# A change to a kernel

A Trainium2 kernel in raw Bass. Each change is traced through the code before it is run; then its result is given, and at the end why.

## The inputs

From the reference program:

~~~python
D_MODEL = 1024
BATCH = 1
SEQ = 512
DEPTH = 2
DEC_BATCH = 8
DEC_SEQ = 1
PAST_LEN = 1024
PAGE_SIZE = 128
HEAD_DIM = 64
A_HEADS = 4
A_KV_HEADS = 2
IDX_HEADS = 4
IDX_DIM = 64
TOPK_MAX = 256
B_HEADS = 4
C_HEADS = 4
D_HEADS = 4
D_GROUPS = 2
D_STATE = 128
D_CONV = 4
D_FF = 2816
FFN_CONV = 3
N_BRANCH = 4
ROPE_THETA = 10000.0
Q_BLOCK = 128
CHUNK = 128
EPS = 1e-6
NEG = -1e30
A_Q = A_HEADS * HEAD_DIM
A_KV = A_KV_HEADS * HEAD_DIM
A_IQ = IDX_HEADS * IDX_DIM
B_W = B_HEADS * HEAD_DIM
C_W = C_HEADS * HEAD_DIM
D_W = D_HEADS * HEAD_DIM
D_BC = D_GROUPS * D_STATE
D_CONV_CH = D_W + 2 * D_BC
IN_SPLITS = (A_Q, A_KV, A_KV, A_IQ, IDX_DIM, IDX_HEADS, B_W, B_W, B_W, C_W, C_W, C_W, C_HEADS, C_HEADS, C_W, D_W, D_CONV_CH, D_HEADS, N_BRANCH * D_MODEL)
IN_W = sum(IN_SPLITS)
kernel_name = 'hybrid_dsa_stickbreak_mlstm_ssd_convffn_step'
f32 = jnp.float32
~~~

The reference program's inputs, by name, type and shape:

~~~text
x_prompt: float32 [1, 512, 1024]
x_sample: float32 [8, 1, 1024]
cache_a_k: float32 [2, 80, 128, 2, 64]
cache_a_v: float32 [2, 80, 128, 2, 64]
cache_a_kidx: float32 [2, 80, 128, 64]
cache_b_k: float32 [2, 80, 128, 4, 64]
cache_b_v: float32 [2, 80, 128, 4, 64]
state_c_C: float32 [2, 8, 4, 64, 64]
state_c_n: float32 [2, 8, 4, 64]
state_c_m: float32 [2, 8, 4]
state_d_conv: float32 [2, 8, 3, 768]
state_d_ssm: float32 [2, 8, 4, 64, 128]
state_ffn_conv: float32 [2, 8, 2, 5632]
page_table: int32 [8, 8]
norm_mix_pre: float32 [2, 1024]
norm_mix_post: float32 [2, 1024]
w_in: float32 [2, 1024, 7760]
c_b_i: float32 [2, 4]
c_b_f: float32 [2, 4]
c_norm: float32 [2, 256]
d_conv_w: float32 [2, 4, 768]
d_conv_b: float32 [2, 768]
d_dt_bias: float32 [2, 4]
d_A_log: float32 [2, 4]
d_D: float32 [2, 4]
d_norm: float32 [2, 256]
w_br_a: float32 [2, 256, 1024]
w_br_b: float32 [2, 256, 1024]
w_br_c: float32 [2, 256, 1024]
w_br_d: float32 [2, 256, 1024]
w_out: float32 [2, 1024, 1024]
norm_ffn_pre: float32 [2, 1024]
norm_ffn_post: float32 [2, 1024]
ffn_up: float32 [2, 1024, 5632]
ffn_conv_w: float32 [2, 3, 5632]
ffn_conv_b: float32 [2, 5632]
ffn_down: float32 [2, 2816, 1024]
~~~

## The kernel

This version passes the check below. Parts that the changes do not touch are left out, as marked.

~~~python
import concourse.bass as bass
from concourse import mybir
from contextlib import ExitStack
L = 2
NPR = 512
NSM = 8
TOK = NPR + NSM
HALF = TOK // 2
DM = 1024
KD = DM // 128
DFF = 2816
JF = DFF // 128
NT = NPR // 128
PAGES = 8
PAST = 1024
POOL = 80
HD = 64
TOPK_P = 128
TOPK_S = 256
RING = 4
SLOT = 8 * 128
NEG = -1e30
TAKEN = -3e38
EPS = 1e-6
AQ, AK, AV, IQ, SM, BQ, BK, BV, CQ, CK, CV, CO, DZ, XX, XB, XC = (
    0, 2, 3, 4, 6, 7, 9, 11, 13, 15, 17, 19, 21, 23, 25, 27)
NPROJ = 29
IKD = 29
NF = 31
MERGED = 23
T_SM, T_AV, T_BV, T_CK, T_CV, T_XX, T_XB = -1, 0, 1, 3, 5, 7, 9
TO_TM = [(SM, T_SM), (AV, T_AV), (BV, T_BV), (BV + 1, T_BV + 1), (CK, T_CK), (CK + 1, T_CK + 1),
         (CV, T_CV), (CV + 1, T_CV + 1), (XX, T_XX), (XX + 1, T_XX + 1), (XB, T_XB), (XB + 1, T_XB + 1)]
V_NPRE, V_NPOST, V_FPRE, V_FPOST, V_CN, V_DN, V_DCW, V_DCB = 0, 8, 16, 24, 32, 34, 36, 60
V_FCW, V_FCB, V_D, V_BI, V_BFD, V_AL, V_SBI, V_SBF, V_SBD, V_SAL = 66, 198, 242, 244, 248, 256, 260, 262, 264, 266
NV = 268
S_N, S_M, S_DC, S_FC = 0, 16, 32, 176
NST = 880
C_ID, C_ONE, C_TRI, C_NTRI, C_NONE, C_PERM, C_DUP1, C_DUP2, C_BLK = (128 * i for i in range(9))
C_SEL = 1152
C_SELP = C_SEL + 512
C_SELS = C_SEL
C_AIW = C_SELP + 256
C_EM = C_AIW + 32
C_EB = C_EM + 8
C_SGN = C_EB + 32
C_EPS = C_SGN + 8
C_COS = C_EPS + 1
C_SIN = C_COS + TOK
NC_ = C_SIN + TOK
OFF = [0, 512, 896, 1152]
TRI_W = 1280
K_REC, V_REC = 512, 384
UPS = PAGES // 2
NU = NSM * UPS
NSPLIT = NPROJ + 32 + 8 + 44 + 22
S_OUT, S_UP, S_DOWN = NPROJ + 32, NPROJ + 40, NPROJ + 84
HI_OF = [15, 16, 17, 18, 19, 20, 9, 10]
K_ORDER = [16, 17, 18, 19, 20] + list(range(16)) + [21]
DOWN_END = [(JF * d + JF - 1) // 8 for d in range(KD)]
CUT = 12
class Signal:
    def __init__(self, sem, per):
        self.sem, self.per, self.n = sem, per, 0
    def nth(self, l, k):
        return self.sem, l * self.per + k + 1
    def all(self, l):
        return self.sem, (l + 1) * self.per
def trunk_kernel(nc, x_in, pages, consts, vecs, states, c_state, d_state, k_c, v_c,
                 w_proj, w_gate, w_br, w_out, w_up, w_down,
                 y_out, ka_o, va_o, ki_o, kb_o, vb_o, pc_o, pn_o, pm_o, dconv_o, dconv_s_o, pssm_o,
# ... lines 72 to 74 left out
    ALU = mybir.AluOpType
    ACT = mybir.ActivationFunctionType
    AX = mybir.AxisListType.X
    ctx = ExitStack()
    with ctx:
        def sb(name, shape, dt=f32):
            return ctx.enter_context(nc.sbuf_tensor(name, shape, dt))
        signals = []
        def sig(name, per):
            s = Signal(ctx.enter_context(nc.semaphore(name)), per)
            signals.append((name, s))
            return s
        X = sb("X", [128, KD, TOK])
        XH = sb("XH", [128, KD, TOK], f32r)
        RB = sb("RB", [128, TOK])
        with nc.sbuf_tensor("FR", [128, NF, TOK], f32r) as FR:
            pass
        F = sb("F", [128, NF, TOK])
        with nc.sbuf_tensor("TM", [128, 11, NT, 128], f32) as TM:
            pass
        WH = sb("WH", [128, 2, SLOT], f32r)
        WL = sb("WL", [128, 2, SLOT], f32r)
        T = sb("T", [128, 11 * NT * 128 - 4 * SLOT])
        R = sb("R", [128, RING, SLOT])
        S = sb("S", [128, 5, TOK])
        with nc.sbuf_tensor("B1", [128, TRI_W], f32) as B1, nc.sbuf_tensor("B2", [128, TRI_W], f32) as B2, \
                nc.sbuf_tensor("B3", [128, TRI_W], f32) as B3:
            pass
        XL = sb("XL", [128, KD, TOK], f32r)
        K = sb("K", [128, NC_])
        V = sb("V", [128, L, NV])
        ST = sb("ST", [128, NST])
        CS = sb("CS", [128, 2, NSM, HD])
        HS = sb("HS", [128, 2, NSM, 128])
        PT = sb("PT", [1, NSM * PAGES], mybir.dt.int32)
        DO = sb("DO", [128, 6, 11])
        FO = sb("FO", [128, 2 * JF, 10])
        RT = sb("RT", [128, NT, 96])
        SMT = sb("SMT", [128, NT, 64])
        NEGA = sb("NEGA", [128, 8])
        SROW = sb("SROW", [128, 512])
        MR = sb("MR", [4, 512])
        ML = sb("ML", [4, 1])
        U4 = sb("U4", [128, 2, NT])
        VU = S[:, 4, 0:512].rearrange("p (v t d) -> p v t d", v=2, t=NT)
        PST = sb("PST", [128, 386])
        M8 = sb("M8", [128, 8])
        MX = sb("MX", [128, 16])
        QI = sb("QI", [64, NSM, 32])
        QA = sb("QA", [128, NSM, 32])
        QB = sb("QB", [128, 2, NSM, 32])
        IWW = sb("IWW", [32, 8])
        DG = sb("DG", [64, 32])
        PA = QB[:, :, :, :].rearrange("p c b h -> p (c b h)")
        SF = S[:, 0:2, :].rearrange("p a t -> p (a t)")
        STM = S[0:8, 2:4, 0:512].rearrange("p a (c d) -> p a c d", d=128)
        SS = sb("SS", [128, 24, 16])
        OS = sb("OS", [128, 32])
        PS = ctx.enter_context(nc.psum_tensor("PS", [128, 8, 512], f32))
        def kc(col, n=128, p0=0, p1=128):
            return K[p0:p1, col:col + n]
        def pair(b):
            return PS[:, b:b + 2, 0:HALF]
        def halves(ap):
            return ap.rearrange("p (a t) -> p a t", a=2)
        def bblock(i, first=0):
            bank, col = ((4, 0), (5, 0), (6, 0), (6, 256))[i]
            return PS[:, bank, col + first:col + NPR - 128 * i]
        PTR = (B3[:, 512:1024], S[:, 4, 0:512])
        ident = kc(C_ID)
# ... lines 145 to 147 left out
        pt_loaded = sig("page_table_loaded", 0)
        st_loaded = sig("states_loaded", 3 * 16)
        slot_full = [sig(f"slot{i}_full", 0) for i in range(RING)]
        tile_used = sig("tile_used", NPROJ + 2 * NU + 40 + 8 + 44 + 22)
        xt_ready = sig("normalised_ready", 16)
        xh_ready = sig("leading_part_ready", 16)
        xl_first = sig("first_chunks_rest_part_ready_again", 4)
        xl_again = sig("rest_part_ready_again", 4)
        w_hi = sig("weight_leading_part_ready", NSPLIT)
        w_lo = sig("weight_rest_part_ready", NSPLIT)
        mg_hi = sig("merged_leading_part_ready", KD)
        mg_lo = sig("merged_rest_part_ready", KD)
        hd_hi = sig("hidden_leading_part_ready", 2 * KD)
        hd_lo = sig("hidden_rest_part_ready", 2 * KD)
        sq_ready = sig("squares_ready", 32)
        sq_added = sig("squares_added", 16)
        sq_summed = sig("squares_summed_by_pe", 16)
        sum_ready = sig("sum_of_squares_ready", 2)
        root_ready = sig("root_ready", 4)
        norm_out = sig("norm_applied", 32)
        proj_out = sig("projection_copied", NPROJ)
        scaled = sig("queries_keys_scaled", 2)
        perm_done = sig("rotated_halves_ready", 7)
# ... lines 171 to 175 left out
        xbc_ready = sig("conv_activated", 6)
        tm_done = sig("transposed", 12)
        tm_ready = sig("token_major_ready", 12)
        sm_v = sig("gate_inputs_ready", 1)
        sm_ln = sig("gate_logs_ready", 2)
# ... lines 181 to 236 left out
        sx_sel = sig("sample_selection_ready", 1)
        sx_bc = sig("sample_selection_broadcast", 1)
# ... lines 239 to 245 left out
        sa_max = sig("sample_a_max", 1)
        sa_exp = sig("sample_a_exp", 1)
# ... lines 248 to 274 left out
        N_STORES = {0: 0}
# ... lines 276 to 279 left out
        FIRST = {"K": CUT, "V": NPROJ + NU, "gate": NPROJ + 2 * NU, "out": NPROJ + 2 * NU + 40,
                 "up": NPROJ + 2 * NU + 48, "down": NPROJ + 2 * NU + 92}
        full_at, at = [], [0] * RING
        for l in range(L):
            for n in range(tiles_per):
                cache = CUT <= n < CUT + NU or FIRST["V"] <= n < FIRST["gate"]
                at[(l * tiles_per + n) % RING] += 32 if cache else 16
                full_at.append(at[(l * tiles_per + n) % RING])
        def slot(l, n):
            return R[:, (l * tiles_per + n) % RING, :]
        def proj(c):
            return c if c < CUT else c + NU
        def tile_done(l, n):
            return tile_used.nth(l, n)
        SPLIT = ([proj(c) for c in range(NPROJ)] + [FIRST["gate"] + 5 * (q // 4) + q % 4 for q in range(32)]
                 + [FIRST["out"] + d for d in range(KD)] + [FIRST["up"] + j for j in range(2 * JF)]
                 + [FIRST["down"] + t for t in range(JF)])
        split_no = {n: m for m, n in enumerate(SPLIT)}
        def half(l, m):
            return (l * NSPLIT + m) % 2
        def full(l, n):
            m = l * tiles_per + n
            return slot_full[m % RING].sem, full_at[m]
        def by_act(u):
            return u >= RING and u % 2 == 1
        def cached(eng, l, n, u, rec, src):
            eng.wait_ge(tile_used.sem, l * tiles_per + n - RING + 1)
            for j in range(2):
                pg = eng.value_load(PT[0:1, 2 * u + j:2 * u + j + 1], min_val=0, max_val=POOL - 1)
                eng.dma_start(slot(l, n)[:, rec * j:rec * (j + 1)],
                              src[l, bass.ds(pg, 1)].rearrange("o p c -> (o p) c")).then_inc(full(l, n)[0], 16)
        block = ctx.enter_context(nc.Block())
        @block.sync
        def _(sp):
            sp.dma_start(PT[:, :], pages).then_inc(pt_loaded.sem, 16)
            for dst, src in ((X[:, :, :], x_in), (K[:, :], consts), (V[:, :, :], vecs)):
                sp.dma_start(dst, src).then_inc(loaded.sem, 16)
            sp.wait_ge(pt_loaded.sem, 16)
            def room(l, n):
                m = l * tiles_per + n
                if m >= RING:
                    sp.wait_ge(tile_used.sem, m - RING + 1)
            def tile(l, n, src, width):
                room(l, n)
                sp.dma_start(slot(l, n)[:, 0:width], src).then_inc(full(l, n)[0], 16)
            for l in range(L):
                if l:
# ... lines 327 to 353 left out
        def _(pe):
            pe.wait_ge(loaded.sem, 48)
            mm = nc.tensor.matmul
            def block_split(w, k, hi, lo, bank, first, last):
                for p, x in ((WH, hi), (WH, lo), (WL, hi)):
                    for a in range(2):
                        i = mm(PS[:, bank + a, 0:HALF], p[:, w, k * 128:(k + 1) * 128],
                               x[:, a * HALF:(a + 1) * HALF], start=first and p is WH and x is hi,
                               stop=last and p is WL)
                return i
            def dense_split(l, n, bank, chunk, before=lambda k: None):
                m = split_no[n]
                pe.wait_ge(*w_hi.nth(l, m))
                pe.wait_ge(*w_lo.nth(l, m))
                for k in range(KD):
                    before(k)
                    hi, lo = chunk(k)
                    i = block_split(half(l, m), k, hi, lo, bank, k == 0, k == KD - 1)
                i.then_inc(tile_used.sem, 1)
            def x_parts(k):
                return XH[:, k, :], XL[:, k, :]
            def normed(l, j):
                return lambda k: pe.wait_ge(*norm_out.nth(l, 8 * j + k))
            def norm_sum(l, j):
                pe.wait_ge(*sq_added.nth(l, 8 * (j // 2) + 7))
                for a in range(2):
                    i = mm(PS[:, 4 + a, 0:HALF], kc(C_ONE), S[:, 2, a * HALF:(a + 1) * HALF], start=True, stop=True)
                i.then_inc(sum_ready.sem, 1)
            def norm_sum_chunks(l, j):
                for k in range(KD):
                    pe.wait_ge(*sq_ready.nth(l, 8 * j + k))
                    for a in range(2):
                        i = mm(PS[:, 4 + a, 0:HALF], kc(C_ONE), S[:, k % 2, a * HALF:(a + 1) * HALF],
                               start=k == 0, stop=k == KD - 1)
                    i.then_inc(sq_summed.sem, 1)
            def finish(i, s):
                i.then_inc(s.sem, 1)
            def values(l, t, h):
                q0 = 64 * (h // 2)
                if t and h == 0:
                    pe.wait_ge(*a_out.nth(l, t - 1))
                pe.wait_ge(*at_trc.nth(l, 4 * t + h))
                for j in range(t + 1):
                    ins = mm(PS[q0:q0 + 64, 2, 128 * (h % 2):128 * (h % 2) + 128], TM[:, T_AV, j, q0:q0 + 64],
                             PTR[h % 2][:, 128 * j:128 * j + 128], start=j == 0, stop=j == t)
                finish(ins, at_pv)
# ... lines 400 to 415 left out
            for l in range(L):
                norm_sum_chunks(l, 0)
                def project(c):
                    if c >= 2:
                        pe.wait_ge(*proj_out.nth(l, c - 2))
                    dense_split(l, proj(c), 2 * (c % 2), x_parts, *[normed(l, 0)] * (c == 0))
# ... lines 422 to 442 left out
                for u in range(NU):
# ... lines 444 to 459 left out
                    for c in range(2):
                        ins = mm(PS[64:96, bank, col:col + 256], QB[:, c, b, :], rec[:, 1 + c],
                                 start=st and c == 0, stop=end and c == 1, skip_group_check=True)
                    ins.then_inc(tile_used.sem, 1)
                finish(mm(PS[0:32, 7, 0:8], K[64:68, C_AIW:C_AIW + 32], F[64:68, SM, NPR:TOK],
                          start=True, stop=True), sx_done)
                for c in range(CUT, NPROJ):
                    project(c)
                    if c == CUT:
                        pe.wait_ge(*sb_zc.nth(l, 0))
                        pe.wait_ge(*sx_iw.nth(l, 0))
                        mm(PS[0:8, 4, :], IWW[:, :], SF[0:32, 0:512], start=True, stop=True)
                        mm(PS[0:8, 5, :], IWW[:, :], SF[0:32, 512:1024], start=True, stop=True)
                        finish(mm(PS[0:8, 7, 0:1], IWW[:, :], SF[0:32, 1024:1025], start=True, stop=True), sx_done)
                    elif c == CUT + 1:
                        for j in range(PAGES):
                            ins = nc.tensor.transpose(PS[:, 6, 32 * j:32 * j + 32], SF[64:96, 128 * j:128 * j + 128],
                                                      K[64:96, C_ID + 64:C_ID + 96])
                        finish(ins, sb_zt)
                    elif c == CUT + 4:
                        pe.wait_ge(*sb_sp.nth(l, 0))
                        mm(PS[:, 7, 0:256], kc(C_NTRI), S[:, 2, 0:256], start=True, stop=False)
                        for k in range(1, PAGES):
                            ins = mm(PS[:, 7, 0:256 - 32 * k], kc(C_NONE), S[:, 2, 32 * k:256], start=False,
                                     stop=k == 7)
                        finish(ins, sb_ac)
                pe.wait_ge(*sx_sel.nth(l, 0))
                for bank, lo, hi in ((4, 0, 512), (5, 512, 1024), (7, 1024, 1025)):
                    ins = mm(PS[32:64, bank, 0:hi - lo], K[0:8, C_EB:C_EB + 32], T[0:8, lo:hi],
                             start=True, stop=True)
                finish(ins, sx_bc)
                pe.wait_ge(*sa_p.nth(l, 0))
                for j in range(PAGES):
                    nc.tensor.transpose(PS[:, 4, 32 * j:32 * j + 32], SF[32:64, 128 * j:128 * j + 128],
                                        K[32:64, C_ID + 32:C_ID + 64])
                finish(mm(PS[:, 7, 0:32], K[32:64, C_ONE:C_ONE + 128], DG[32:64, :], start=True, stop=True), sa_tr)
                pe.wait_ge(*sa_trc.nth(l, 0))
                pe.wait_ge(*sa_own.nth(l, 0))
                pe.wait_ge(*rope_done.nth(l, 5))
                for i, (src, dst) in enumerate(TO_TM):
                    if i >= 4:
                        pe.wait_ge(*tm_ready.nth(l, i - 4))
                    pe.wait_ge(*(xbc_ready.nth(l, src - XX) if src >= XX else proj_out.nth(l, src)))
                    if src == CK:
                        pe.wait_ge(*scaled.nth(l, 1))
                    for t in range(NT):
                        ins = nc.tensor.transpose(PS[:, 4 + i % 4, t * 128:(t + 1) * 128],
                                                  F[:, src, t * 128:(t + 1) * 128], ident)
                    finish(ins, tm_done)
                pe.wait_ge(*sm_cin.nth(l, 0))
                pe.wait_ge(*tm_ready.nth(l, 11))
                CIN = SMT[:, :, 16:24]
                mm(PS[:, 4, 0:32], kc(C_TRI), CIN, start=True, stop=False)
                for k in range(1, NT):
                    ins = mm(PS[:, 4, 8 * k:32], kc(C_ONE), SMT[:, 0:NT - k, 16:24], start=False, stop=k == NT - 1)
                finish(ins, sm_cum)
                pe.wait_ge(*sm_rt.nth(l, 0))
                for t in range(NT):
                    ins = nc.tensor.transpose(PS[0:96, 5, t * 128:(t + 1) * 128], RT[:, t, :], ident)
                finish(ins, sm_tr)
                pe.wait_ge(*xbc_ready.nth(l, 5))
                pe.wait_ge(*q_pad.nth(l, 0))
# ... lines 522 to 551 left out
                def broadcast(v):
                    if v:
                        pe.wait_ge(*ex_arg.nth(l, v - 1))
                    p0 = 0 if v < 4 else 32
                    col = C_SEL + 128 * (v % 4)
                    finish(mm(PS[:, 4, :], K[p0:p0 + 4, col:col + 128], SROW[p0:p0 + 4, :],
                              start=True, stop=True), bc_done)
                broadcast(0)
                for v in range(8):
                    h, c, r0 = v % 4, (v % 4) // 2, 64 * (v % 2)
                    E = (B1, B2)[v % 2]
# ... lines 563 to 639 left out
                    def logits(i, start):
                        return mm(bblock(i), F[r0:r0 + 64, BK + c, 128 * i:128 * i + 128],
                                  F[r0:r0 + 64, BQ + c, 128 * i:NPR], start=start, stop=True)
# ... lines 643 to 645 left out
                    def attend(h):
                        q0 = 64 * (h // 2)
                        finish(mm(PS[:, h % 2, 0:w], F[q0:q0 + 64, AQ + h % 2, 128 * t:128 * t + 128],
                                  F[q0:q0 + 64, AK, 0:w], start=True, stop=True), at_qk)
# ... lines 650 to 690 left out
                def again(k):
                    pe.wait_ge(*(xl_first.nth(l, k) if k < 4 else xl_again.nth(l, k - 4)))
# ... lines 693 to 710 left out
                def merged(k):
                    pe.wait_ge(*mg_hi.nth(l, k))
                    pe.wait_ge(*mg_lo.nth(l, k))
# ... lines 714 to 726 left out
                for d in range(KD):
# ... lines 728 to 730 left out
                        pe.wait_ge(*up_evac.nth(l, 2 * JF - 4 + d))
                    for k in range(JF):
                        t, e = divmod(JF * d + k, 8)
                        n = FIRST["down"] + t
                        m = S_DOWN + t
                        q, bank = K_ORDER[k], 2 * (d % 2)
                        if e == 0 or k == 0:
                            pe.wait_ge(*full(l, n))
                            pe.wait_ge(*w_hi.nth(l, m))
                            pe.wait_ge(*w_lo.nth(l, m))
                        if d == 0:
                            pe.wait_ge(*h_ready.nth(l, q))
                        if q < 2 * KD:
                            if d == 0:
                                pe.wait_ge(*hd_hi.nth(l, q))
                                pe.wait_ge(*hd_lo.nth(l, q))
                            ins = block_split(half(l, m), e, (XH, XL)[q // KD][:, q % KD, :], FR[:, q, :], bank, False,
                                              False)
                        else:
                            for a in range(2):
                                ins = mm(PS[:, bank + a, 0:HALF], slot(l, n)[:, 128 * e:128 * e + 128],
                                         F[:, q, a * HALF:(a + 1) * HALF], start=k == 0, stop=k == JF - 1)
                        if k == JF - 1:
                            ins.then_inc(dn_done.sem, 1)
                            if e == 7:
                                pe.wait_ge(*dn_done.nth(l, d))
                                pe.sem_inc(tile_used.sem, 1)
                        elif e == 7:
                            ins.then_inc(tile_used.sem, 1)
                norm_sum(l, 3)
        @block.scalar
        def _(act):
            A = nc.scalar.activation
            def do(ins, s=act_own):
                ins.then_inc(s.sem, 1)
                s.n += 1
                act.wait_ge(s.sem, s.n)
            stores = [0]
            def store(dst, src):
                act.dma_start(dst, src).then_inc(stored.sem, 16)
            act.wait_ge(loaded.sem, 48)
            act.wait_ge(pt_loaded.sem, 16)
            def squares(l, j, before):
                for k in range(KD):
                    before(k)
                    if k >= 2:
                        act.wait_ge(*sq_summed.nth(l, 8 * (j // 2) + k - 2))
                    do(A(S[:, k % 2, :], X[:, k, :], ACT.Square), sq_ready)
            def split(l, m):
                if m < NSPLIT:
                    act.wait_ge(*full(l, SPLIT[m]))
                    if m >= 2:
                        act.wait_ge(*tile_done(l, SPLIT[m - 2]))
                    elif l:
                        act.wait_ge(*tile_done(l - 1, SPLIT[NSPLIT - 2 + m]))
                    do(A(WH[:, half(l, m), :], slot(l, SPLIT[m]), ACT.Copy), w_hi)
            def leading(l, half):
                for k in range(KD):
                    act.wait_ge(*xt_ready.nth(l, 8 * half + k))
                    do(A(XH[:, k, :], S[:, k % 2, :], ACT.Copy), xh_ready)
            def root(l, j):
                act.wait_ge(*(sum_ready.nth(l, j // 2) if j % 2 else sq_summed.nth(l, 4 * j + 7)))
                do(A(halves(S[:, 3, :]), pair(4), ACT.Sqrt, bias=eps, scale=1.0 / DM), root_ready)
            for l in range(L):
# ... lines 795 to 802 left out
                def wide(ap):
                    return ap.rearrange("p (a c) -> p a c", a=2)
                for c in range(NPROJ):
                    act.wait_ge(*tile_done(l, proj(c)))
                    if c + 2 < NPROJ and c + 2 not in (CUT, CUT + 1):
                        split(l, c + 2)
                    do(A(halves(F[:, c, :]), pair(2 * (c % 2)), ACT.Copy), proj_out)
                    if c == CUT - 1:
                        for u in range(NU):
                            if by_act(u):
                                cached(act, l, FIRST["K"] + u, u, K_REC, k_c)
                        split(l, CUT)
                        split(l, CUT + 1)
                        act.wait_ge(*sx_done.nth(l, 0))
                        do(A(wide(SF[0:32, 0:1024]), PS[0:32, 4:6, :], ACT.Relu))
                        do(A(SF[0:32, 1024:1025], PS[0:32, 6, 0:1], ACT.Relu))
                        do(A(wide(SF[32:64, 0:1024]), PS[32:64, 4:6, :], ACT.Copy))
                        do(A(SF[32:64, 1024:1025], PS[32:64, 6, 0:1], ACT.Copy))
                        do(A(wide(SF[64:96, 0:1024]), PS[64:96, 4:6, :], ACT.Copy), sb_zc)
                    elif c == CUT:
                        act.wait_ge(*sx_done.nth(l, 1))
                        do(A(wide(T[0:8, 0:1024]), PS[0:8, 4:6, :], ACT.Copy))
                        do(A(T[0:8, 1024:1025], PS[0:8, 7, 0:1], ACT.Copy), sx_score)
                    elif c == CUT + 1:
                        act.wait_ge(*sb_zt.nth(l, 0))
                        do(A(S[:, 3, 0:256], PS[:, 6, 0:256], ACT.Copy))
                        do(A(S[:, 4, 0:256], S[:, 3, 0:256], ACT.Abs))
                        do(A(S[:, 4, 0:256], S[:, 4, 0:256], ACT.Exp, scale=-1.0))
                        do(A(S[:, 4, 0:256], S[:, 4, 0:256], ACT.Ln, bias=one), sb_ln)
                    elif c == CUT + 6:
                        act.wait_ge(*sb_arg.nth(l, 0))
                        do(A(PA[:, 256:512], S[:, 3, 0:256], ACT.Exp), sb_a)
                act.wait_ge(*sa_max.nth(l, 0))
                do(A(SF[32:64, 0:1025], SF[32:64, 0:1025], ACT.Exp, bias=MX[32:64, 8:9], scale=0.125,
                     accum_out=MX[32:64, 9:10]), sa_exp)
                act.wait_ge(*sa_tr.nth(l, 0))
                do(A(PA[:, 0:256], PS[:, 4, 0:256], ACT.Copy), sa_trc)
                if l:
                    act.wait_ge(stored.sem, N_STORES_UPTO[l - 1])
                for c in range(7):
                    if c < 6:
                        if c >= 2:
                            pass
                        else:
                            act.wait_ge(*rope_done.nth(l, 5))
                        do(A(S[:, c % 2, :], F[:, XX + c, :], ACT.Identity,
                             bias=V[:, l, V_DCB + c:V_DCB + c + 1],
                             scale=V[:, l, V_DCW + 4 * c + 3:V_DCW + 4 * c + 4]), cv_init)
                    if c >= 1:
                        act.wait_ge(*cv_done.nth(l, c - 1))
                        do(A(DO[:, c - 1, :], F[:, XX + c - 1, NPR - 3:TOK], ACT.Copy), cv_saved)
                        do(A(F[:, XX + c - 1, :], S[:, (c - 1) % 2, :], ACT.Silu), xbc_ready)
                for i, (src, dst) in enumerate(TO_TM):
                    act.wait_ge(*tm_done.nth(l, i))
                    src_t = PS[:, 4 + i % 4, :].rearrange("p (t c) -> p t c", c=128)
                    if dst == T_SM:
                        do(A(SMT[:, :, 48:64], src_t[:, :, 64:80], ACT.Copy), tm_ready)
                    else:
                        do(A(TM[:, dst, :, :], src_t, ACT.Copy), tm_ready)
                act.wait_ge(*sm_v.nth(l, 0))
                do(A(SMT[:, :, 8:16], SMT[:, :, 0:8], ACT.Abs))
                do(A(SMT[:, :, 8:16], SMT[:, :, 8:16], ACT.Exp, scale=-1.0))
                do(A(SMT[:, :, 8:16], SMT[:, :, 8:16], ACT.Ln, bias=one), sm_ln)
                do(A(NEGA[:, 4:8], V[:, l, V_AL:V_AL + 4], ACT.Exp), sm_ln)
                act.wait_ge(*sm_tr.nth(l, 0))
                do(A(SROW[0:96, :], PS[0:96, 5, :], ACT.Copy), sm_row)
                act.wait_ge(*sm_g.nth(l, 0))
                do(A(SROW[0:4, :], SROW[0:4, :], ACT.Copy, scale=-1.0))
                do(A(ML[:, :], MR[:, NPR - 1:NPR], ACT.Copy))
                do(A(MR[:, :], MR[:, :], ACT.Exp, scale=-1.0), sm_em)
                store(pm_o[l], ML[:, :])
                act.wait_ge(*rope_done.nth(l, 5))
# ... lines 875 to 883 left out
                do(A(SS[:, 5:7, :], SS[:, 3:5, :], ACT.Abs))
                do(A(SS[:, 5:7, :], SS[:, 5:7, :], ACT.Exp, scale=-1.0))
                do(A(SS[:, 5:7, :], SS[:, 5:7, :], ACT.Ln, bias=one))
                do(A(SS[:, 17, 0:2], V[:, l, V_SAL:V_SAL + 2], ACT.Exp), r_ln)
                act.wait_ge(*r_arg.nth(l, 0))
                do(A(SS[:, 11:15, :], SS[:, 7:11, :], ACT.Exp), r_exp)
                act.wait_ge(*r_tr.nth(l, 0))
                do(A(S[0:8, 2:4, 0:512], PS[0:8, 0:2, :], ACT.Copy), r_trc)
# ... lines 892 to 895 left out
                def decays(v):
                    h, E = v % 4, (B1, B2)[v % 2]
                    act.wait_ge(*bc_done.nth(l, v))
                    if v >= 2:
                        act.wait_ge(*num_done.nth(l, v - 2))
                    for i in range(NT):
                        col = SMT[:, i, 40 + h:41 + h] if v < 4 else RT[:, i, 32 + h:33 + h]
                        do(A(E[:, OFF[i]:OFF[i] + NPR - 128 * i], PS[:, 4, 128 * i:NPR], ACT.Relu, bias=col,
                             scale=-1.0), ex_arg if i == NT - 1 else act_own)
                    do(A(E[:, :], E[:, :], ACT.Exp, scale=-1.0), ex_done)
# ... lines 906 to 970 left out
                def merged_leading(k):
                    act.wait_ge(*br_used.nth(l, 4 * k + 3))
                    do(A(FR[:, HI_OF[k], :], F[:, MERGED + k, :], ACT.Copy), mg_hi)
# ... lines 974 to 985 left out
                def evac(l, j, d, out):
                    do(A(halves(F[:, out + d, :]), pair(2 * (d % 2)), ACT.Copy))
                    if d >= 2:
                        act.wait_ge(*sq_added.nth(l, 8 * (j // 2) + d - 2))
                    else:
                        act.wait_ge(*(br_used.nth(l, 31) if j == 1 else h_ready.nth(l, JF - 1)))
                    do(A(halves(S[:, d % 2, :]), pair(2 * (d % 2)), ACT.Square), sq_ready)
# ... lines 993 to 1024 left out
                for t in range(JF):
# ... lines 1026 to 1029 left out
                    if t + 2 < JF:
                        split(l, S_DOWN + t + 2)
                    elif l + 1 < L:
                        split(l + 1, t + 2 - JF)
                root(l, 3)
        @block.vector
        def _(dve):
            v_ = nc.vector
            def do(ins, s=dve_own):
                ins.then_inc(s.sem, 1)
                s.n += 1
                dve.wait_ge(s.sem, s.n)
            def tt(out, a, b, op, s=dve_own):
                do(v_.tensor_tensor(out, a, b, op), s)
            def stt(out, a, sc, b, o0, o1, s=dve_own):
                do(v_.scalar_tensor_tensor(out, a, sc, b, o0, o1), s)
            def ts(out, a, s1, s2, o0, o1, s=dve_own):
                do(v_.tensor_scalar(out, a, s1, s2, o0, o1), s)
# ... lines 1048 to 1050 left out
            def add_squares(l, j, k):
                    dve.wait_ge(*sq_ready.nth(l, 8 * j + k))
                    if k == 0:
                        do(v_.tensor_copy(S[:, 2, :], S[:, 0, :]), sq_added)
                    else:
                        tt(S[:, 2, :], S[:, 2, :], S[:, k % 2, :], ALU.add, sq_added)
            def split(l, m):
                if m < NSPLIT:
                    dve.wait_ge(*w_hi.nth(l, m))
                    tt(WL[:, half(l, m), :], slot(l, SPLIT[m]), WH[:, half(l, m), :].bitcast(f32), ALU.subtract, w_lo)
            def pre_norm(l, j, col):
                dve.wait_ge(*root_ready.nth(l, j))
                do(v_.reciprocal(RB[:, :], S[:, 3, :]))
                def rest(k):
                    dve.wait_ge(*xh_ready.nth(l, 4 * j + k))
                    tt(XL[:, k, :], S[:, k % 2, :], XH[:, k, :].bitcast(f32), ALU.subtract, norm_out)
                for k in range(KD):
                    if k >= 2:
                        rest(k - 2)
                    stt(S[:, k % 2, :], X[:, k, :], V[:, l, col + k:col + k + 1], RB[:, :], ALU.mult, ALU.mult,
                        xt_ready)
                rest(6)
                rest(7)
            def post_norm(l, j, col, out):
                if j == 1:
                    for k in range(KD):
                        split(l, S_OUT + k + 2)
                        add_squares(l, j, k)
                else:
                    for t in range(JF):
# ... lines 1081 to 1083 left out
                        if t + 2 < JF:
                            split(l, S_DOWN + t + 2)
                        elif l + 1 < L:
                            split(l + 1, t + 2 - JF)
                dve.wait_ge(*root_ready.nth(l, j))
                do(v_.reciprocal(S[:, 3, :], S[:, 3, :]))
# ... lines 1090 to 1092 left out
            for l in range(L):
                def vc(col, n=1, p0=0, p1=128):
                    return V[p0:p1, l, col:col + n]
# ... lines 1096 to 1099 left out
                def rotate(i):
                    dve.wait_ge(*perm_done.nth(l, i))
                    if i < 5:
                        c = [AQ, AQ + 1, AK, IQ, IQ + 1][i]
                        tt(S[:, 0, :], F[:, c, :], kc(C_COS, TOK), ALU.mult)
                        tt(halves(S[:, 1, :]), pair(4 + 2 * (i % 2)), halves(kc(C_SIN, TOK)), ALU.mult, perm_used)
                        tt(F[:, c, :], S[:, 0, :], S[:, 1, :], ALU.add, rope_done)
                    elif i == 5:
                        tt(halves(S[:, 0, :]), pair(6), halves(kc(C_COS, TOK)), ALU.mult, perm_used)
                    else:
                        tt(halves(S[:, 1, :]), pair(4), halves(kc(C_SIN, TOK)), ALU.mult, perm_used)
                        tt(F[:, IKD, :], S[:, 0, :], S[:, 1, :], ALU.add, rope_done)
                for m in range(CUT):
                    if m >= 2:
                        split(l, m)
                    if m >= CUT - 2:
                        for i in range(2 * (m - CUT + 2), 2 * (m - CUT + 2) + 2):
                            rotate(i)
                for i in range(4, 7):
# ... lines 1119 to 1121 left out
                def place(t, h):
                    return t.rearrange("p b c -> p (b c)")[:, h:h + 36 * 7 + 1:36]
                for h in range(4):
                    r0 = 64 * (h % 2)
                    do(v_.tensor_copy(place(QI[:, :, :], h), F[r0:r0 + 64, IQ + h // 2, NPR:TOK]))
                    do(v_.tensor_copy(place(QB[r0:r0 + 64, h // 2, :, :], h), F[r0:r0 + 64, BQ + h // 2, NPR:TOK]))
                    r0 = 64 * (h // 2)
                    do(v_.tensor_copy(place(QA[r0:r0 + 64, :, :], h), F[r0:r0 + 64, AQ + h % 2, NPR:TOK]),
                       q_pad if h == 3 else dve_own)
                split(l, CUT)
                split(l, CUT + 1)
                dve.wait_ge(*sx_done.nth(l, 0))
                stt(IWW[:, :], PS[0:32, 7, 0:8], 1.0 / 16, K[0:32, C_EM:C_EM + 8], ALU.mult, ALU.mult, sx_iw)
                dve.wait_ge(*sx_score.nth(l, 0))
                m = CUT + 2
                for k in range(TOPK_S // 8):
                    if k % 2 == 0 and m < NPROJ:
                        split(l, m)
                        m += 1
                    if k == 4:
                        dve.wait_ge(*sb_ln.nth(l, 0))
                        stt(S[:, 2, 0:256], S[:, 3, 0:256], 0.0, S[:, 4, 0:256], ALU.max, ALU.add, sb_sp)
                    if k == 8:
                        dve.wait_ge(*sb_ac.nth(l, 0))
                        tt(S[:, 3, 0:256], S[:, 3, 0:256], PS[:, 7, 0:256], ALU.add, sb_arg)
                    do(v_.max(M8[0:8, :], T[0:8, 0:PAST + 1]))
                    do(v_.match_replace(T[0:8, 0:PAST + 1], M8[0:8, :], T[0:8, 0:PAST + 1], TAKEN))
                while m < NPROJ:
                    split(l, m)
                    m += 1
                ts(T[0:8, 0:PAST + 1], T[0:8, 0:PAST + 1], TAKEN / 2, None, ALU.is_le, ALU.bypass, sx_sel)
                def wide(ap):
                    return ap.rearrange("p (a c) -> p a c", a=2)
                dve.wait_ge(*sx_bc.nth(l, 0))
                ts(wide(T[32:64, 0:1024]), PS[32:64, 4:6, :], -NEG, NEG, ALU.mult, ALU.add)
                ts(T[32:64, 1024:1025], PS[32:64, 7, 0:1], -NEG, NEG, ALU.mult, ALU.add)
                tt(SF[32:64, 0:1025], SF[32:64, 0:1025], T[32:64, 0:1025], ALU.add)
                do(v_.reduce_max(MX[32:64, 8:9], SF[32:64, 0:1025], AX))
                ts(MX[32:64, 8:9], MX[32:64, 8:9], -0.125, None, ALU.mult, ALU.bypass, sa_max)
                dve.wait_ge(*sa_exp.nth(l, 0))
                do(v_.reciprocal(MX[32:64, 9:10], MX[32:64, 9:10]))
                ts(SF[32:64, 0:1025], SF[32:64, 0:1025], MX[32:64, 9:10], None, ALU.mult, ALU.bypass)
                ts(DG[32:64, :], K[32:64, C_ID + 32:C_ID + 64], SF[32:64, 1024:1025], None, ALU.mult, ALU.bypass,
                   sa_p)
                dve.wait_ge(*sa_tr.nth(l, 0))
# ... lines 1167 to 1179 left out
                dve.wait_ge(*scaled.nth(l, 1))
                dve.wait_ge(*tm_ready.nth(l, 0))
                t0 = SMT[:, :, 48:64]
                def bc3(ap, n, axis_len):
                    return ap.unsqueeze(1).to_broadcast([128, n, axis_len])
# ... lines 1185 to 1201 left out
                tt(MR[:, :], SROW[0:4, :], PS[64:68, 5, :], ALU.add, sm_g)
                dve.wait_ge(*tm_ready.nth(l, 9))
                for c in range(2):
                    x4 = TM[:, T_XX + c, :, :].rearrange("p t (h d) -> p t h d", h=2)
                    tt(x4, x4, SMT[:, :, 28 + 2 * c:30 + 2 * c].unsqueeze(3).to_broadcast([128, NT, 2, HD]), ALU.mult)
                def fs(c0):
                    return F[:, c0:c0 + 2, NPR:TOK]
                def ss(i):
                    return SS[:, i, :].rearrange("p (c b) -> p c b", c=2)
                def bb(col):
                    return vc(col, 2).unsqueeze(2).to_broadcast([128, 2, NSM])
# ... lines 1213 to 1254 left out
                    def over(i):
                        return SS[:, i, 8 * c:8 * c + 8].unsqueeze(2).to_broadcast([128, NSM, wide])
# ... lines 1257 to 1273 left out
                for v in range(8):
                    h, c, r0 = v % 4, (v % 4) // 2, 64 * (v % 2)
                    E = (B1, B2)[v % 2]
# ... lines 1277 to 1354 left out
                def merged_rest(k):
                    dve.wait_ge(*mg_hi.nth(l, k))
                    tt(FR[:, MERGED + k, :], F[:, MERGED + k, :], FR[:, HI_OF[k], :].bitcast(f32), ALU.subtract, mg_lo)
# ... lines 1358 to 1391 left out
                for k in range(2 * KD):
                    dve.wait_ge(*hd_hi.nth(l, k))
                    tt(FR[:, k, :], F[:, k, :], (XH, XL)[k // KD][:, k % KD, :].bitcast(f32), ALU.subtract, hd_lo)
                post_norm(l, 3, V_FPOST, JF)
        @block.gpsimd
        def _(pool):
            g_ = nc.gpsimd
            def do(ins, s=pool_own):
                ins.then_inc(s.sem, 1)
                s.n += 1
                pool.wait_ge(s.sem, s.n)
            def diagonal(buf, i, base):
                return g_.affine_select(out=buf[:, OFF[i]:OFF[i] + 128], in_=buf[:, OFF[i]:OFF[i] + 128],
                                        pattern=[[1, 128]], compare_op=ALU.is_ge, fill=0.0, base=base,
                                        channel_multiplier=-1)
            pool.wait_ge(loaded.sem, 48)
            for l in range(L):
                pool.wait_ge(*proj_out.nth(l, BQ + 1))
                do(g_.tensor_scalar(F[:, BQ:BQ + 2, :], F[:, BQ:BQ + 2, :], 0.125, None, ALU.mult), scaled)
                pool.wait_ge(*proj_out.nth(l, CK + 1))
                do(g_.tensor_scalar(F[:, CK:CK + 2, :], F[:, CK:CK + 2, :], 0.125, None, ALU.mult), scaled)
                pool.wait_ge(*r_trc.nth(l, 0))
                for s in range(8):
                    if s >= 2:
                        pool.wait_ge(*r_bc.nth(l, s - 2))
                    md = (B1, B2)[s % 2]
                    id8 = K[0:8, C_ID:C_ID + 8]
                    if s < 4:
                        out = md[0:8, 0:1024].rearrange("p (h b d) -> p h b d", h=2, b=NSM)
                        for hh in range(2):
                            do(g_.tensor_tensor(out[:, hh], STM[:, s // 4, s % 4, 64 * hh:64 * hh + 64].unsqueeze(1)
                                                .to_broadcast([8, NSM, HD]),
                                                id8.unsqueeze(2).to_broadcast([8, NSM, HD]), ALU.mult),
                               r_md if hh else pool_own)
                    else:
                        out = md[0:8, 0:1024].rearrange("p (b d) -> p b d", b=NSM)
                        do(g_.tensor_tensor(out, STM[:, s // 4, s % 4, :].unsqueeze(1).to_broadcast([8, NSM, 128]),
                                            id8.unsqueeze(2).to_broadcast([8, NSM, 128]), ALU.mult), r_md)
                for v in range(8):
                    h, c, r0, E = v % 4, (v % 4) // 2, 64 * (v % 2), (B1, B2)[v % 2]
                    pool.wait_ge(*ex_done.nth(l, v))
                    for i in range(NT):
                        do(diagonal(E, i, 0))
                    if v >= 2:
                        pool.wait_ge(*num_done.nth(l, v - 2))
                    src = TM[:, T_CV + c, :, r0:r0 + 64] if v < 4 else TM[:, T_XX + c, :, r0:r0 + 64]
                    for i in range(NT):
                        last = OFF[i] + NPR - 128 * i - 1
# ... lines 1440 to 1443 left out
                for t in range(NT):
                    pool.wait_ge(*ix_sum.nth(l, t))
                    blk = B3[:, 128 * t:128 * t + 128]
                    do(g_.affine_select(out=blk, in_=blk, pattern=[[-1, 128]], compare_op=ALU.is_ge, fill=NEG,
                                        base=0, channel_multiplier=1), ix_mask)
                    pool.wait_ge(*sp_done.nth(l, t))
                    for i in range(NT):
                        do(diagonal(B1, i, -1), sp_mask if i == NT - 1 else pool_own)
                    pool.wait_ge(*a_exp.nth(l, t))
                    for i in range(NT):
                        do(diagonal(B2, i, -1), a_mask if i == NT - 1 else pool_own)
                pool.wait_ge(*pv_done.nth(l, 3))
                for k in range(4):
                    rest = T[:, 0:TOK]
# ... lines 1458 to 1460 left out
N_MID, N_END, N_ALL = 15, 17, 17
N_STORES_MID = [16 * (N_ALL * l + N_MID) for l in range(L)]
N_STORES_UPTO = [16 * N_ALL * (l + 1) for l in range(L)] + [16 * (N_ALL * L + 1)]
def _f(a, *order):
    return a
def kernel(**inputs):
# ... lines 1467 to 1487 left out
    def tiles(m, kk, nn):
        return m.reshape(L, kk, 128, nn, 128).transpose(0, 3, 2, 1, 4).reshape(L, nn, 128, kk * 128)
# ... lines 1490 to 1500 left out
    def fm(v, n):
        return v.reshape(L, n, 128).transpose(0, 2, 1)
    def bcast(v):
        return np.broadcast_to(v[:, None, :], (L, 128, v.shape[1]))
    def heads(v):
        return np.repeat(v.reshape(L, 2, 2), 64, 2).transpose(0, 2, 1)
# ... lines 1507 to 1562 left out
    def dram(name):
        arr[name] = np.ascontiguousarray(arr[name])
        return nc.dram_tensor(name, arr[name].shape, dt_of(arr[name].dtype), kind="ExternalInput").ap()
# ... lines 1566 to 1570 left out
    outs = {n: nc.dram_tensor(n, s, mybir.dt.float32, kind="ExternalOutput").ap() for n, s in shapes.items()}
# ... lines 1572 to 1577 left out
    def rows(t, c):
        return t.reshape(L, -1, c, TOK).transpose(0, 3, 2, 1).reshape(L, TOK, -1)
# ... lines 1580 to 1607 left out
~~~

## The check

Each version is built for the chip and then run in the instruction-level simulator with its race detector on. The run must end, and the outputs must be finite and agree with the reference within bounds. A version can fail by a data race, a semaphore race, a deadlock, NaN or inf, wrong values, a read of memory that it has not written, or a refusal by the build. The simulator fills memory that was never written with NaN and refuses most reads of bytes that still belong to an earlier tile.

## Change 1, to the kernel above

~~~diff
--- before.py
+++ after.py
@@ -59,6 +59,7 @@
 K_ORDER = [16, 17, 18, 19, 20] + list(range(16)) + [21]
 DOWN_END = [(JF * d + JF - 1) // 8 for d in range(KD)]
 CUT = 12
+BY_POOL = NPROJ - CUT - 2
 class Signal:
     def __init__(self, sem, per):
         self.sem, self.per, self.n = sem, per, 0
@@ -154,7 +155,8 @@
         xl_first = sig("first_chunks_rest_part_ready_again", 4)
         xl_again = sig("rest_part_ready_again", 4)
         w_hi = sig("weight_leading_part_ready", NSPLIT)
-        w_lo = sig("weight_rest_part_ready", NSPLIT)
+        w_lo = sig("weight_rest_part_ready", NSPLIT - BY_POOL)
+        w_lo_p = sig("weight_rest_part_ready_by_pool", BY_POOL)
         mg_hi = sig("merged_leading_part_ready", KD)
         mg_lo = sig("merged_rest_part_ready", KD)
         hd_hi = sig("hidden_leading_part_ready", 2 * KD)
@@ -297,6 +299,10 @@
         split_no = {n: m for m, n in enumerate(SPLIT)}
         def half(l, m):
             return (l * NSPLIT + m) % 2
+        def lo_ready(l, m):
+            if CUT + 2 <= m < NPROJ:
+                return w_lo_p.nth(l, m - CUT - 2)
+            return w_lo.nth(l, m if m < NPROJ else m - BY_POOL)
         def full(l, n):
             m = l * tiles_per + n
             return slot_full[m % RING].sem, full_at[m]
@@ -364,7 +370,7 @@
             def dense_split(l, n, bank, chunk, before=lambda k: None):
                 m = split_no[n]
                 pe.wait_ge(*w_hi.nth(l, m))
-                pe.wait_ge(*w_lo.nth(l, m))
+                pe.wait_ge(*lo_ready(l, m))
                 for k in range(KD):
                     before(k)
                     hi, lo = chunk(k)
@@ -483,11 +489,12 @@
                             ins = mm(PS[:, 7, 0:256 - 32 * k], kc(C_NONE), S[:, 2, 32 * k:256], start=False,
                                      stop=k == 7)
                         finish(ins, sb_ac)
-                pe.wait_ge(*sx_sel.nth(l, 0))
-                for bank, lo, hi in ((4, 0, 512), (5, 512, 1024), (7, 1024, 1025)):
-                    ins = mm(PS[32:64, bank, 0:hi - lo], K[0:8, C_EB:C_EB + 32], T[0:8, lo:hi],
-                             start=True, stop=True)
-                finish(ins, sx_bc)
+                    elif c == NPROJ - 3:
+                        pe.wait_ge(*sx_sel.nth(l, 0))
+                        for bank, lo, hi in ((4, 0, 512), (5, 512, 1024), (7, 1024, 1025)):
+                            ins = mm(PS[32:64, bank, 0:hi - lo], K[0:8, C_EB:C_EB + 32], T[0:8, lo:hi],
+                                     start=True, stop=True)
+                        finish(ins, sx_bc)
                 pe.wait_ge(*sa_p.nth(l, 0))
                 for j in range(PAGES):
                     nc.tensor.transpose(PS[:, 4, 32 * j:32 * j + 32], SF[32:64, 128 * j:128 * j + 128],
@@ -737,7 +744,7 @@
                         if e == 0 or k == 0:
                             pe.wait_ge(*full(l, n))
                             pe.wait_ge(*w_hi.nth(l, m))
-                            pe.wait_ge(*w_lo.nth(l, m))
+                            pe.wait_ge(*lo_ready(l, m))
                         if d == 0:
                             pe.wait_ge(*h_ready.nth(l, q))
                         if q < 2 * KD:
@@ -832,13 +839,21 @@
                     elif c == CUT + 6:
                         act.wait_ge(*sb_arg.nth(l, 0))
                         do(A(PA[:, 256:512], S[:, 3, 0:256], ACT.Exp), sb_a)
-                act.wait_ge(*sa_max.nth(l, 0))
-                do(A(SF[32:64, 0:1025], SF[32:64, 0:1025], ACT.Exp, bias=MX[32:64, 8:9], scale=0.125,
-                     accum_out=MX[32:64, 9:10]), sa_exp)
+                    elif c == NPROJ - 2:
+                        act.wait_ge(*sa_max.nth(l, 0))
+                        do(A(SF[32:64, 0:1025], SF[32:64, 0:1025], ACT.Exp, bias=MX[32:64, 8:9], scale=0.125,
+                             accum_out=MX[32:64, 9:10]), sa_exp)
                 act.wait_ge(*sa_tr.nth(l, 0))
                 do(A(PA[:, 0:256], PS[:, 4, 0:256], ACT.Copy), sa_trc)
                 if l:
                     act.wait_ge(stored.sem, N_STORES_UPTO[l - 1])
+                def token_major(i):
+                    act.wait_ge(*tm_done.nth(l, i))
+                    src_t = PS[:, 4 + i % 4, :].rearrange("p (t c) -> p t c", c=128)
+                    if TO_TM[i][1] == T_SM:
+                        do(A(SMT[:, :, 48:64], src_t[:, :, 64:80], ACT.Copy), tm_ready)
+                    else:
+                        do(A(TM[:, TO_TM[i][1], :, :], src_t, ACT.Copy), tm_ready)
                 for c in range(7):
                     if c < 6:
                         if c >= 2:
@@ -852,13 +867,9 @@
                         act.wait_ge(*cv_done.nth(l, c - 1))
                         do(A(DO[:, c - 1, :], F[:, XX + c - 1, NPR - 3:TOK], ACT.Copy), cv_saved)
                         do(A(F[:, XX + c - 1, :], S[:, (c - 1) % 2, :], ACT.Silu), xbc_ready)
-                for i, (src, dst) in enumerate(TO_TM):
-                    act.wait_ge(*tm_done.nth(l, i))
-                    src_t = PS[:, 4 + i % 4, :].rearrange("p (t c) -> p t c", c=128)
-                    if dst == T_SM:
-                        do(A(SMT[:, :, 48:64], src_t[:, :, 64:80], ACT.Copy), tm_ready)
-                    else:
-                        do(A(TM[:, dst, :, :], src_t, ACT.Copy), tm_ready)
+                    token_major(c)
+                for i in range(7, len(TO_TM)):
+                    token_major(i)
                 act.wait_ge(*sm_v.nth(l, 0))
                 do(A(SMT[:, :, 8:16], SMT[:, :, 0:8], ACT.Abs))
                 do(A(SMT[:, :, 8:16], SMT[:, :, 8:16], ACT.Exp, scale=-1.0))
@@ -1057,7 +1068,9 @@
             def split(l, m):
                 if m < NSPLIT:
                     dve.wait_ge(*w_hi.nth(l, m))
-                    tt(WL[:, half(l, m), :], slot(l, SPLIT[m]), WH[:, half(l, m), :].bitcast(f32), ALU.subtract, w_lo)
+                    v_.tensor_tensor(WL[:, half(l, m), :], slot(l, SPLIT[m]), WH[:, half(l, m), :].bitcast(f32),
+                                     ALU.subtract).then_inc(w_lo.sem, 1)
+                    dve.wait_ge(*lo_ready(l, m))
             def pre_norm(l, j, col):
                 dve.wait_ge(*root_ready.nth(l, j))
                 do(v_.reciprocal(RB[:, :], S[:, 3, :]))
@@ -1133,11 +1146,7 @@
                 dve.wait_ge(*sx_done.nth(l, 0))
                 stt(IWW[:, :], PS[0:32, 7, 0:8], 1.0 / 16, K[0:32, C_EM:C_EM + 8], ALU.mult, ALU.mult, sx_iw)
                 dve.wait_ge(*sx_score.nth(l, 0))
-                m = CUT + 2
                 for k in range(TOPK_S // 8):
-                    if k % 2 == 0 and m < NPROJ:
-                        split(l, m)
-                        m += 1
                     if k == 4:
                         dve.wait_ge(*sb_ln.nth(l, 0))
                         stt(S[:, 2, 0:256], S[:, 3, 0:256], 0.0, S[:, 4, 0:256], ALU.max, ALU.add, sb_sp)
@@ -1146,9 +1155,6 @@
                         tt(S[:, 3, 0:256], S[:, 3, 0:256], PS[:, 7, 0:256], ALU.add, sb_arg)
                     do(v_.max(M8[0:8, :], T[0:8, 0:PAST + 1]))
                     do(v_.match_replace(T[0:8, 0:PAST + 1], M8[0:8, :], T[0:8, 0:PAST + 1], TAKEN))
-                while m < NPROJ:
-                    split(l, m)
-                    m += 1
                 ts(T[0:8, 0:PAST + 1], T[0:8, 0:PAST + 1], TAKEN / 2, None, ALU.is_le, ALU.bypass, sx_sel)
                 def wide(ap):
                     return ap.rearrange("p (a c) -> p a c", a=2)
@@ -1408,6 +1414,11 @@
             for l in range(L):
                 pool.wait_ge(*proj_out.nth(l, BQ + 1))
                 do(g_.tensor_scalar(F[:, BQ:BQ + 2, :], F[:, BQ:BQ + 2, :], 0.125, None, ALU.mult), scaled)
+                for m in range(CUT + 2, NPROJ):
+                    pool.wait_ge(*w_hi.nth(l, m))
+                    g_.tensor_tensor(WL[:, half(l, m), :], slot(l, SPLIT[m]), WH[:, half(l, m), :].bitcast(f32),
+                                     ALU.subtract).then_inc(w_lo_p.sem, 1)
+                    pool.wait_ge(*lo_ready(l, m))
                 pool.wait_ge(*proj_out.nth(l, CK + 1))
                 do(g_.tensor_scalar(F[:, CK:CK + 2, :], F[:, CK:CK + 2, :], 0.125, None, ALU.mult), scaled)
                 pool.wait_ge(*r_trc.nth(l, 0))
~~~

### Trace

**Step 1. Hunks in order.**
- `BY_POOL = NPROJ - CUT - 2` = 29-12-2 = 15.
- `w_lo` per layer becomes 135-15 = 120; new `w_lo_p` has 15.
- `lo_ready(l, m)` maps a split to its semaphore.
- `dense_split` waits on `lo_ready`.
- PE: the selection broadcast (PS[32:64], banks 4, 5, 7) moves to after `project(26)`.
- PE down loop waits on `lo_ready`.
- ACT: the exp on SF[32:64] moves to c == 27.
- ACT: `token_major(i)` for i = 0..6 goes into the conv loop, 7..11 after it.
- DVE `split` increments `w_lo` explicitly; its splits 14..28 leave the top-k loop.
- Pool performs splits 14..28 into WL, between the BQ and CK scalings.

**Step 2. Numbers of `w_lo` and `w_lo_p`.** NSPLIT = 29+32+8+44+22 = 135. DVE splits m = 0..13, then 29..134. For m = 13, `w_lo.nth(0,13)` is 14. For m = 29, `m - BY_POOL` = 14, value 15. For m = 134, 119, value 120. Layer 1, m = 0: 120+1 = 121. The sequence has no gap. Pool: m = 14 gives 1, m = 28 gives 15, and layer 1's m = 14 gives 16. Each semaphore has one incrementing engine, which waits for every own increment before the next. Replacing `do` drops `s.n += 1` for `w_lo`, but the new wait takes its value from `lo_ready`, so no stale count is used.

**Step 3. Is WL[half] free when Pool writes?** For m = 14, half 0 was last read by PE for m = 12. ACT's `split` does `act.wait_ge(*tile_done(l, SPLIT[m - 2]))` before the copy that raises `w_hi`. Pool waits on `w_hi.nth(l, 14)`. The chain is PE tile 12 complete, ACT copy complete, Pool. Middle m = 20 rests on tile 18 and m = 28 on tile 26. In layer 1, half is (135+m)%2; the pair still alternates. DVE's earlier write of m = 12 was waited for by PE before its matmuls, so the handover between writers is ordered too. At m = 29 DVE waits on `w_hi` 29, behind tile 27.

**Step 4. Can the slot be refilled during Pool's read?** The load for tile n+4 needs `tile_used` to cover n. PE raises it after matmuls behind `lo_ready(l, m)`, which Pool's completed subtraction raises. ACT waited for `full` before `w_hi`, so the DMA data has landed. Ordered on both sides.

**Step 5. Is the Pool instruction legal?** `g_.tensor_tensor` reads R and WH viewed as f32 and writes WL in f32r, all SBUF, 128 partitions by 1024. No PSUM operand. Each Q7 core handles its own 16 partitions; producer and consumer engines wait on completion semaphores. The Trainium skill's page "SBUF — State Buffer" gives the Pool/DVE shared ports as a lock that blocks, which costs time but does not alter data. The Trainium skill does not say anything about an f32r output on Pool; the arithmetic is the ordinary fp32 elementwise path with the same output dtype as before. A small doubt remains.

**Step 6. Pool's place in its queue.** Pool waits on `proj_out` for BQ+1 = 8 first, met before c = 12. PE `project(14)` needs `w_lo_p` 1; Pool needs `w_hi` 14, raised by ACT at c = 12 after tile 12. Last: m = 28 needs ACT at c = 26 after tile 26. Nothing here waits for the CK scaling, now after split 28. Its readers, PE at `src == CK` and DVE at `scaled.nth(l, 1)`, come after the projections. No cycle.

**Step 7. The moved broadcast.** After `project(26)` PE waits on `sx_sel`. DVE's top-k needs `sx_score` (ACT c = 12), `sb_ln` (ACT c = 13) and `sb_ac` (PE c = 16). All precede. ACT c = 18 needs `sb_arg` from DVE k = 8, also free of later work. Banks: projections use 0..3. Bank 7's 0:256 was read by DVE at k = 8, before `sx_sel` in its completed order. PS[0:8, 4:6] and [0:8, 7] were read before `sx_score`. SF's copies from PS[32:64] finished before `sb_zc`. PSUM is free, and while DVE reads banks 4, 5, 7, PE writes only 0..3. Every matmul uses `start=True` for its own quadrant and bank.

**Step 8. What did the old position of `sx_bc` promise?** It used to follow all projections; now only 26. DVE next touches T[32:64], SF, MX and DG. T begins after WL, so tiles 27 and 28 in WH and WL are untouched. DVE then waits for `sa_tr`, which PE raises after project(28). The conv inputs F[27], F[28] are read behind ACT, which finished its projection loop. Closed.

**Step 9. ACT at c = 27.** It first copies projection 27, then waits on `sa_max`, which needs `sx_bc` (PE after 26). `project(26)` needs `proj_out` 24. Split 28 was issued at c = 26. PE's project(28) needs `proj_out` 26, already given. No cycle. `sa_exp` then frees DVE; `sa_p` frees PE after project(28). ACT c = 28 proceeds from tile 28. SF[64:96] was read by PE at c = 13, disjoint partitions anyway.

**Step 10. `token_major` inside the conv loop: can it block?** At c = 0, ACT issues `cv_init` 0, then waits for `tm_done` 0. PE needs `sa_trc` (issued earlier by ACT), `sa_own`, `rope_done` and projection SM. The line raising `sa_own` is left out, between `dve.wait_ge(*sa_tr...)` and the wait on `scaled`, or elsewhere; whether it precedes the DVE conv is not printed. Were it after conv, DVE would wait for `cv_init` 1 while ACT waits for `tm_done`: a cycle. The printed lines do not establish it. For i = 1..6 the sources are AV, BV, BV+1, CK, CK+1, CV; none needs `xbc_ready`. i = 4 needs `scaled` 1, from Pool after `proj_out` 16, and `tm_ready` 0, already given. XX starts at i = 8, needing `xbc_ready` 0, given at c = 1. Conv outputs 0..5 are all issued by c = 6, before `token_major(7)`.

**Step 11. Do early TM writes strike live bytes?** TM occupies WH, WL, T at 512 columns per index. Indices 0..5, written in the loop, cover WH and half of WL. `tm_done` follows PE's last projection, which itself waited for Pool's split 28. Conv's printed operands are S, F and V; S is separate. The 48:64 columns of SMT go to DVE behind `tm_ready` 0. PSUM banks 4..7 are reused behind `tm_ready` i-4. Ordered.

**Step 12. Weighing.** No certain fault appears. The riskiest new access is Pool's write of WL[half], closed by ACT's wait on `tile_done(l, SPLIT[m - 2])` ahead of `w_hi`. Residual risks are the hidden position of `sa_own` and the f32r output on Pool. The forecast is that the version passes.

Verdict before the run: it passes the check (chance of passing: 86 in 100).

### Result

The version passed the check.

## Why change 1 passed

A near version failed with a semaphore race:

~~~text
SemaphoreRace: Pool (I-29931) increments semaphore 113:weight_rest_part_ready from 14 to 15 and is not ordered after DVE (I-25231)'s wait for it >= 14, which can be met by DVE (I-25229) (incremented it to 14) and also by this update: on hardware the wait may pass after either.
~~~

From that version to this one:

~~~diff
--- before.py
+++ after.py
@@ -60,4 +60,5 @@
 DOWN_END = [(JF * d + JF - 1) // 8 for d in range(KD)]
 CUT = 12
+BY_POOL = NPROJ - CUT - 2
 class Signal:
     def __init__(self, sem, per):
@@ -155,5 +156,6 @@
         xl_again = sig("rest_part_ready_again", 4)
         w_hi = sig("weight_leading_part_ready", NSPLIT)
-        w_lo = sig("weight_rest_part_ready", NSPLIT)
+        w_lo = sig("weight_rest_part_ready", NSPLIT - BY_POOL)
+        w_lo_p = sig("weight_rest_part_ready_by_pool", BY_POOL)
         mg_hi = sig("merged_leading_part_ready", KD)
         mg_lo = sig("merged_rest_part_ready", KD)
@@ -298,4 +300,8 @@
         def half(l, m):
             return (l * NSPLIT + m) % 2
+        def lo_ready(l, m):
+            if CUT + 2 <= m < NPROJ:
+                return w_lo_p.nth(l, m - CUT - 2)
+            return w_lo.nth(l, m if m < NPROJ else m - BY_POOL)
         def full(l, n):
             m = l * tiles_per + n
@@ -365,5 +371,5 @@
                 m = split_no[n]
                 pe.wait_ge(*w_hi.nth(l, m))
-                pe.wait_ge(*w_lo.nth(l, m))
+                pe.wait_ge(*lo_ready(l, m))
                 for k in range(KD):
                     before(k)
@@ -739,5 +745,5 @@
                             pe.wait_ge(*full(l, n))
                             pe.wait_ge(*w_hi.nth(l, m))
-                            pe.wait_ge(*w_lo.nth(l, m))
+                            pe.wait_ge(*lo_ready(l, m))
                         if d == 0:
                             pe.wait_ge(*h_ready.nth(l, q))
@@ -1065,5 +1071,5 @@
                     v_.tensor_tensor(WL[:, half(l, m), :], slot(l, SPLIT[m]), WH[:, half(l, m), :].bitcast(f32),
                                      ALU.subtract).then_inc(w_lo.sem, 1)
-                    dve.wait_ge(*w_lo.nth(l, m))
+                    dve.wait_ge(*lo_ready(l, m))
             def pre_norm(l, j, col):
                 dve.wait_ge(*root_ready.nth(l, j))
@@ -1412,6 +1418,6 @@
                     pool.wait_ge(*w_hi.nth(l, m))
                     g_.tensor_tensor(WL[:, half(l, m), :], slot(l, SPLIT[m]), WH[:, half(l, m), :].bitcast(f32),
-                                     ALU.subtract).then_inc(w_lo.sem, 1)
-                    pool.wait_ge(*w_lo.nth(l, m))
+                                     ALU.subtract).then_inc(w_lo_p.sem, 1)
+                    pool.wait_ge(*lo_ready(l, m))
                 pool.wait_ge(*proj_out.nth(l, CK + 1))
                 do(g_.tensor_scalar(F[:, CK:CK + 2, :], F[:, CK:CK + 2, :], 0.125, None, ALU.mult), scaled)
~~~

The easiest place to break was the handover of the weight-rest splits from DVE to Pool. Both engines write both halves of `WL` in turn, as `half(l, m)` alternates, and a consumer knows a half is ready only by a count.

In the near version both engines raised `w_lo`. The message gives Pool's step from 14 to 15 as unordered with DVE's wait for >= 14, the wait after split 13. Pool's split 14 waits only on `w_hi`. ACT raises that after `tile_done` for tile 12, and PE ran tile 12 on the count for split 12. Nothing there follows DVE's subtraction for 13. If Pool's increment landed first, the count would reach 14 with split 13 unfinished, and PE's wait for 14 could pass too (likely; not run).

Here Pool raises `w_lo_p`, and DVE alone raises `w_lo`. `lo_ready` sends 14..28 to `w_lo_p` and closes the gap with `m - BY_POOL`: split 13 waits for 14, split 29 for 15, split 134 for 120. Each engine waits for its own increment before its next.

The deciding rule fits the message: an increment that a wait does not count, but that could help to meet it, must be ordered after the wait or after the increments that the wait counts. The buffer itself is kept by ACT's `tile_done(l, SPLIT[m - 2])` wait ahead of `w_hi`.

The trace in hindsight. The forecast was right. Step 2 decided it: it recounted both semaphores (14, 15, 120, 121; 1, 15, 16) and stated "Each semaphore has one incrementing engine", which is exactly what the near version lacked. Steps 3 and 4 close the buffer and slot reuse. Step 10 rested on a left-out line, the one that raises `sa_own`; the pass rules out the cycle it asked about in the simulator. Step 5's doubt over an f32r output on Pool is settled for the build and simulator only; the chip was not run. Step 12 names the `WL` write as the riskiest access, while the near failure lay in the count.

To carry over. When part of a stream of work moves to a second engine, check whether both engines raise one counting semaphore; if an increment by one is ordered neither after the waits for the other's nor after the increments that those waits count, give each its own semaphore and recount every consumer's index across the gap and the layer boundary.
